# Residual network of gated feed-forward, recurrent mixers, attention and memory cross-attention

A Trainium2 kernel in raw Bass, and a series of changes to it. Each change is traced through the code, then its result is given.

The kernel keeps the residual `x` feature-major in SBUF as eight tiles of 512 columns and runs one opening block, then a device loop of two layers. Each block normalises `x` into a high and a low part, multiplies on PE with weights split the same way (three products per tile), and adds the outcome back to `x`. SP streams the weight chunks through two slots; ACT makes their high part and POOL their low part. Eight PSUM banks hold products and sums of squares, and four `tmp` buffers hold intermediates. The calls on PE, ACT, DVE and POOL are recorded in `Queue`, those that signal with a `Count`, by default on their engine's semaphore; `wait`, `barrier`, `bank_read` and the `end_` names are what order the engines.

## The inputs

The reference program's inputs, by name, type and shape:

~~~text
x: float32 [1, 512, 1024]
norm_mix: float32 [1, 1024]
w_in: float32 [1, 1024, 4104]
ssd_conv_w: float32 [1, 4, 1024]
ssd_conv_b: float32 [1, 1024]
ssd_dt_bias: float32 [1, 8]
ssd_a_log: float32 [1, 8]
ssd_d: float32 [1, 8]
ssd_norm: float32 [1, 512]
lru_conv_w: float32 [1, 4, 512]
lru_conv_b: float32 [1, 512]
lru_wa: float32 [1, 8, 64, 64]
lru_ba: float32 [1, 512]
lru_wx: float32 [1, 8, 64, 64]
lru_bx: float32 [1, 512]
lru_lambda: float32 [1, 512]
w_out: float32 [1, 1536, 1024]
norm_ffn: float32 [1, 1024]
w_gate: float32 [1, 1024, 2816]
w_up: float32 [1, 1024, 2816]
w_down: float32 [1, 2816, 1024]
norm_final: float32 [1024]
mem_2: float32 [1, 256, 1024]
ffn1_pre_g_2: float32 [2, 1024]
ffn1_w_gate_2: float32 [2, 1024, 2816]
ffn1_w_up_2: float32 [2, 1024, 2816]
ffn1_w_down_2: float32 [2, 2816, 1024]
ffn1_post_g_2: float32 [2, 1024]
mix_pre_g_2: float32 [2, 1024]
w_in_2: float32 [2, 1024, 3352]
cmp_pe_2: float32 [2, 2, 32, 64]
cmp_w1_2: float32 [2, 2, 2048, 256]
cmp_w2_2: float32 [2, 2, 256, 64]
nsa_out_g_2: float32 [2, 512]
ret_gn_g_2: float32 [2, 512]
w_out_2: float32 [2, 1024, 1024]
mix_post_g_2: float32 [2, 1024]
xa_pre_g_2: float32 [2, 1024]
xa_mem_g_2: float32 [2, 1024]
xa_wq_2: float32 [2, 1024, 1024]
xa_wk_2: float32 [2, 1024, 1024]
xa_wv_2: float32 [2, 1024, 1024]
xa_wo_2: float32 [2, 1024, 1024]
xa_post_g_2: float32 [2, 1024]
ffn2_pre_g_2: float32 [2, 1024]
ffn2_w_gate_2: float32 [2, 1024, 2816]
ffn2_w_up_2: float32 [2, 1024, 2816]
ffn2_w_down_2: float32 [2, 2816, 1024]
ffn2_post_g_2: float32 [2, 1024]
~~~

## The kernel

This version passes the check below. Parts that the changes do not touch are left out, as marked.

~~~python
import math
from contextlib import contextmanager
import numpy as np
import concourse.bass as bass
from concourse import mybir
F32 = mybir.dt.float32
F32R = mybir.dt.float32r
ACT = mybir.ActivationFunctionType
ALU = mybir.AluOpType
AX_X = mybir.AxisListType.X
ET = mybir.EngineType
P = 128
T = 512
TB = T // P
D = 1024
KT = D // P
MEM = 256
CHUNK = 2048
FF = 2816
FT = FF // P
FPAIR = FT // 2
LAYERS = 2
HEADS = 8
DH = 64
NEG = -1e30
EPS = 1e-6
SSD_EPS = 1e-5
MAIN = (mybir.EngineType.PE, mybir.EngineType.Activation, mybir.EngineType.DVE, mybir.EngineType.Pool)
CONST_COLS = {}
# ... lines 30 to 32 left out
    def add(name, a):
        CONST_COLS[name] = (sum(p.shape[1] for p in parts), a.shape[1])
        parts.append(a.astype(np.float32))
# ... lines 36 to 57 left out
CONSTS = const_table()
CHUNK_DEC = [math.exp(P * math.log(1.0 - 2.0 ** (-5.0 - h))) for h in range(4)]
SLOPES = [2.0 ** -(h + 1) for h in range(HEADS)]
PAR1 = {}
PAR2 = {}
def _cols(table, spec):
    at = 0
    for name, n in spec:
        table[name] = (at, n)
        at += n
    return at
# ... lines 69 to 75 left out
    def __init__(self, sem, loops):
        self.sem, self.loops, self.value = sem, loops, None
class Before:
    def __init__(self, loop, name):
        self.loop, self.name = loop, name
class Chunks:
    def __init__(self, sem, mul, off):
        self.sem, self.mul, self.off = sem, mul, off
class Item:
    def __init__(self, engine, what, count, inc, loops):
        self.engine, self.what, self.count, self.inc, self.loops = engine, what, count, inc, loops
        self.chunks = 0
class Loop:
    def __init__(self, n):
        self.n, self.items, self.var, self.per, self.names = n, [], None, {}, {}
    def before(self, name):
        return Before(self, name)
class Engine:
    def __init__(self, queue, name, handle):
        self.queue, self.name, self.handle, self.latest = queue, name, handle, None
    def wait(self, *counts):
        for c in counts:
            if isinstance(c, (list, tuple)):
                self.wait(*c)
            elif c is not None:
                self.queue.add(Item(self, c, None, 0, tuple(self.queue.loops)))
    def do(self, fn, signal=True, sem=None, inc=1):
        count = Count(sem or self.name, tuple(self.queue.loops)) if signal else None
        self.queue.add(Item(self, fn, count, inc, tuple(self.queue.loops)))
        if sem is None:
            self.latest = count
        return count
class Queue:
    def __init__(self, nc):
        self.nc, self.items, self.loops, self.sems = nc, [[]], [], {}
        self.PE, self.ACT, self.DVE, self.POOL = (Engine(self, n, e) for n, e in (
            ("pe", nc.tensor), ("act", nc.scalar), ("dve", nc.vector), ("pool", nc.gpsimd)))
        self.engines = (self.PE, self.ACT, self.DVE, self.POOL)
    def add(self, item):
        self.items[-1].append(item)
    def sem(self, name):
        if name not in self.sems:
            self.sems[name] = self.nc.alloc_semaphore("s_" + name)
        return self.sems[name]
    @contextmanager
    def loop(self, n):
        l = Loop(n)
        self.add(l)
        self.items.append(l.items)
        self.loops.append(l)
        yield l
        self.items.pop()
        self.loops.pop()
    def barrier(self):
        reached = [e.latest for e in self.engines if e.latest is not None]
        for e in self.engines:
            e.wait(*reached)
# ... lines 133 to 145 left out
    def value(self, wait):
        c, factors = wait.what, {}
        if isinstance(c, Chunks):
            return c.sem, wait.chunks * c.mul + c.off, {l: l.per.get("hi", 0) * c.mul for l in wait.loops}
        back = None
        if isinstance(c, Before):
# ... lines 152 to 163 left out
    def emit(self):
        self.final = {}
        self.number(self.items[0], self.final)
        self.emit_items(self.items[0])
# ... lines 168 to 182 left out
class Kernel:
    def __init__(self, nc, wstream, xT, memT, consts, par1, lru_w, par2, outT):
        self.nc = nc
        self.g = Queue(nc)
# ... lines 187 to 192 left out
    def place_memory(self):
        nc = self.nc
        self.top = (nc.sbuf_base + 63) // 64 * 64
        def put(name, cols, dt=F32, at=None):
            t = nc.alloc_sbuf_tensor_at(name, [P, cols], dt, offset=self.top if at is None else at)
            if at is None:
                self.top += (cols * 4 + 63) // 64 * 64
            return t
# ... lines 201 to 215 left out
        self.bank = [nc.alloc_psum_tensor(f"bank{b}", [P, T], F32) for b in range(8)]
        self.bank_read = [[] for _ in range(8)]
    def arena(self, start, end):
        at = [start]
        def put(name, cols, dt=F32):
            t = self.nc.alloc_sbuf_tensor_at(name, [P, cols], dt, offset=at[0])
            at[0] += (cols * 4 + 31) // 32 * 32
            assert at[0] <= end, (name, at[0] - end)
            return t
        put.at = at
        return put
    def c(self, name, a=0, n=None):
        o, w = CONST_COLS[name]
        return self.consts[:, o + a:o + (w if n is None else a + n)]
    def p1(self, name, a=0, n=1):
        o = PAR1[name][0]
        return self.par1[:, o + a:o + a + n]
    def p2(self, name, a=0, n=1):
        o = PAR2[name][0]
        return self.par2[:, o + a:o + a + n]
    def r(self, a):
        return a() if callable(a) else a
    def act(self, out, in_, func, **kw):
        return self.ACT.do(lambda: self.nc.scalar.activation(self.r(out), self.r(in_), func, **kw))
    def tt(self, out, a, b, op, engine=None):
        e = engine or self.DVE
        return e.do(lambda: e.handle.tensor_tensor(self.r(out), self.r(a), self.r(b), op))
    def ts(self, out, a, s1, op0, s2=None, op1=None):
        if op1 is None:
            return self.DVE.do(lambda: self.nc.vector.tensor_scalar(self.r(out), self.r(a), s1, None, op0))
        return self.DVE.do(lambda: self.nc.vector.tensor_scalar(self.r(out), self.r(a), s1, s2, op0, op1))
    def stt(self, out, a, s, b, op0, op1):
        return self.DVE.do(lambda: self.nc.vector.scalar_tensor_tensor(self.r(out), self.r(a), s, self.r(b), op0, op1))
    def copy(self, out, a):
        return self.DVE.do(lambda: self.nc.vector.tensor_copy(out, a))
    def memset(self, out, value):
        return self.DVE.do(lambda: self.nc.vector.memset(out, value))
    def reciprocal(self, out, a):
        return self.DVE.do(lambda: self.nc.vector.reciprocal(out, a))
    def reduce(self, out, a, op, negate=None):
        return self.DVE.do(lambda: self.nc.vector.tensor_reduce(out, a, AX_X, op, negate=negate))
    def mm(self, out, lhsT, rhs, start, stop, skip=False):
        return self.PE.do(lambda: self.nc.tensor.matmul(out, lhsT, rhs, start=start, stop=stop, skip_group_check=skip),
                          signal=stop)
    def transpose(self, out, in_):
        n = in_.shape[0]
        return self.PE.do(lambda: self.nc.tensor.transpose(out, in_, self.c("ident")[0:n, 0:n]))
    def load(self, out, in_, sem):
        return self.ACT.do(lambda: self.nc.scalar.dma_start(out, self.r(in_)), sem=sem, inc=16)
    def split(self, src, hi, lo, *deps, war=()):
        self.ACT.wait(*deps, *war)
        a = self.act(hi, src, ACT.Copy)
        hif = (lambda: self.r(hi).bitcast(F32))
        self.DVE.wait(a)
        b = self.tt(lo, src, hif, ALU.subtract)
        return [a, b]
    def barrier(self):
        self.g.barrier()
        self.bank_read = [[] for _ in range(8)]
    def split(self, src, hi, lo):
        hi_done = self.act(hi, src, ACT.Copy)
        self.DVE.wait(hi_done)
        lo_done = self.tt(lo, src, lambda: self.r(hi).bitcast(F32), ALU.subtract)
        return [hi_done, lo_done]
    def split_next_chunk(self, slot, products):
        raw, hi, lo = self.raw[slot], self.whi[slot], self.wlo[slot]
        loaded = Chunks(f"raw{slot}", 8, 16 if slot == 0 else 8)
        self.ACT.wait(loaded, products)
        self.ACT.do(lambda: self.nc.scalar.activation(hi[:, :], raw[:, :], ACT.Copy), sem="hi")
        hi_there = Chunks("hi", 1, 0)
        self.POOL.wait(hi_there)
        self.POOL.do(lambda: self.nc.gpsimd.tensor_tensor(lo[:, :], raw[:, :], hi[:, :].bitcast(F32), ALU.subtract), sem="lo")
    def chunk(self, body):
        slot = self.slot
        self.PE.wait(Chunks("hi", 1, -1), Chunks("lo", 1, -1))
        products = yield from body(self.whi[slot], self.wlo[slot])
        self.slot ^= 1
        self.split_next_chunk(slot, products)
    def mm3(self, out, l, r, start, stop, signal=False):
        self.mm(out, l[0], r[0], start, False)
        self.mm(out, l[0], r[1], False, False)
        return self.PE.do(lambda: self.nc.tensor.matmul(out, l[1], r[0], start=False, stop=stop), signal=stop or signal)
    def weights_stationary(self, *args, **kw):
        for _ in self.stationary_steps(*args, **kw):
            pass
    def weights_moving(self, *args, **kw):
        for _ in self.moving_steps(*args, **kw):
            pass
    def stationary_steps(self, banks, acts, nk, evac, k0=0, ktot=None, width=T, ready_k=None):
        ktot = ktot or nk
        part = acts if callable(acts) else (lambda k: [a[:, k * width:(k + 1) * width] for a in acts])
        def body(hi, lo):
            for m in range(2):
                b = banks[m]
                if k0 == 0:
                    self.PE.wait(self.bank_read[b])
                for k in range(nk):
                    ws = [w[:, k * 256 + m * P:k * 256 + m * P + P] for w in (hi, lo)]
                    if ready_k is not None and m == 0:
                        self.PE.wait(ready_k[k0 + k])
                    tile_done = self.mm3(self.bank[b][:, 0:width], ws, part(k0 + k), k0 + k == 0, k0 + k == ktot - 1,
                                         signal=k == nk - 1)
                    if k == 4:
                        self.add_sums_due()
                    if width == T or k % 2:
                        yield
                if k0 + nk == ktot:
                    self.bank_read[b] = [evac(m, b, tile_done)]
            return tile_done
        yield from self.chunk(body)
    def moving_steps(self, acts, c0, n, evac, banks, nblk=TB, width=T, also=None):
        def body(hi, lo):
            if also is not None:
                also(hi, lo)
            for tb in range(nblk):
                b = banks[tb % len(banks)]
                self.PE.wait(self.bank_read[b])
                for k in range(KT):
                    ws = [w[:, k * 256 + c0:k * 256 + c0 + n] for w in (hi, lo)]
                    o = k * width + tb * P
                    tile_done = self.mm3(self.bank[b][:, 0:n], [a[:, o:o + P] for a in acts], ws, k == 0, k == KT - 1)
                    if k % 2:
# ... lines 338 to 341 left out
    def seed_sums(self, b):
        self.PE.wait(self.bank_read[b])
        z = self.c("zeros")
        self.mm(self.bank[b][:, 0:TB], z[:, 0:P], z[:, 0:TB], True, False, skip=True)
    def add_sums(self, sq, b, nblk=TB):
        for tb in range(nblk):
            o = sq[:, tb * P:(tb + 1) * P]
            added = self.PE.do(lambda tb=tb, o=o: self.nc.tensor.matmul(
                self.bank[b][:, tb:tb + 1], o, self.c("ones"), start=False, stop=True, skip_group_check=True),
                signal=tb == nblk - 1)
        return added
    def sum_later(self, sq, b, squared, note):
        self.sums_due.append((sq, b, squared, note))
    def add_sums_due(self):
        for sq, b, squared, note in self.sums_due:
            self.PE.wait(squared)
            note(self.add_sums(sq, b))
        self.sums_due = []
    def squares_of_x(self, made=None):
        self.seed_sums(0)
        added = []
        for k in range(KT):
            t = self.tmp[k % 2]
            self.ACT.wait(made[k] if made else None, added[k - 2] if k >= 2 else None)
            squared = self.act(t[:, :], self.x[:, k * T:(k + 1) * T], ACT.Square)
            self.PE.wait(squared)
            added.append(self.add_sums(t, 0))
        return added[-1]
    def rstd_rows(self, bs, bb, summed, nblk=TB):
        ms, rs = self.stat[:, 0:nblk], self.stat[:, 4:4 + nblk]
        self.DVE.wait(summed)
        mean = self.ts(ms, self.bank[bs][:, 0:nblk], 1.0 / D, ALU.mult, s2=EPS, op1=ALU.add)
        self.bank_read[bs] = [mean]
        self.POOL.wait(mean)
        root = self.tt(rs, ms, self.c("half_neg", 0, nblk), ALU.pow, engine=self.POOL)
        self.PE.wait(root, self.bank_read[bb])
        for tb in range(nblk):
            rows = self.mm(self.bank[bb][:, tb * P:(tb + 1) * P], rs[:, tb:tb + 1].to_broadcast([P, P]), self.c("ident"),
                           tb == 0, True, skip=True)
        return rows
    def norm_to_h(self, bs, bb, summed, gain, src=None, hi=None, lo=None, width=T, nblk=TB):
        src = src or self.x
        hi, lo = hi or self.hhi, lo or self.hlo
        rows = self.rstd_rows(bs, bb, summed, nblk=nblk)
        parts = []
        for k in range(KT):
            t, o = self.tmp[k % 2], slice(k * width, (k + 1) * width)
            self.DVE.wait(rows if k == 0 else None, parts[k - 2] if k >= 2 else None)
            scaled = self.stt(t[:, 0:width], src[:, o], gain(k), self.bank[bb][:, 0:width], ALU.mult, ALU.mult)
            self.ACT.wait(scaled)
            parts.append(self.split(t[:, 0:width], hi[:, o], lo[:, o]))
        self.bank_read[bb] = [scaled]
        return parts
    def feed_forward(self, h_parts, post):
        self.names += 1
        put = self.arena(self.at_big, self.big_end)
        ahi, alo = put(f"ff{self.names}_ahi", FT * T, F32R), put(f"ff{self.names}_alo", FT * T, F32R)
        tmp, g = self.tmp, self.g
        with g.loop(FPAIR) as pair:
            for b in range(4):
                self.bank_read[b] = [pair.before(f"bank{b}")]
            sig, gated = [None, None], [None, None]
            def gate(m, b, tile_done):
                self.ACT.wait(tile_done, pair.before(f"split{m}"))
                sig[m] = self.act(tmp[m][:, :], self.bank[b][:, :], ACT.Tanh, scale=0.5)
                self.DVE.wait(sig[m])
                gated[m] = self.stt(tmp[2 + m][:, :], tmp[m][:, :], 1.0, self.bank[b][:, :], ALU.add, ALU.mult)
                pair.names[f"bank{b}"] = gated[m]
            def up(m, b, tile_done):
                self.DVE.wait(tile_done, gated[m])
                a = self.stt(tmp[m][:, :], tmp[2 + m][:, :], 0.5, self.bank[b][:, :], ALU.mult, ALU.mult)
                pair.names[f"bank{b}"] = a
                at = lambda t: (lambda: t[:, bass.ds(pair.var * (2 * T) + m * T, T)])
                self.ACT.wait(a)
                pair.names[f"split{m}"] = self.split(tmp[m][:, :], at(ahi), at(alo))[1]
            self.weights_stationary([0, 1], [self.hhi, self.hlo], KT, gate, ready_k=h_parts)
            self.weights_stationary([2, 3], [self.hhi, self.hlo], KT, up)
        self.bank_read = [[pair.names[f"bank{b}"]] for b in range(4)] + [[] for _ in range(4)]
        self.PE.wait(pair.names["split1"])
        self.ACT.wait(self.PE.latest)
        self.seed_sums(0)
        with g.loop(2) as half:
            for b in range(4, 8):
                self.bank_read[b] = [half.before(f"bank{b}")]
            for two in range(2):
                def evac(m, b, tile_done, two=two):
                    j = two * 2 + m
                    at = lambda t: (lambda: t[:, bass.ds(half.var * (4 * T) + j * T, T)])
                    half.names[f"bank{b}"] = post(at, j, b, tile_done, half)
                for k0, nk in ((0, 8), (8, 8), (16, 6)):
                    self.weights_stationary([4 + 2 * two, 5 + 2 * two], [ahi, alo], nk, evac, k0=k0, ktot=FT)
            self.add_sums_due()
        for b in range(4, 8):
            self.bank_read[b] = [half.names[f"bank{b}"]]
        return half.names["sum3"]
    def ff_residual(self, at, j, b, tile_done, half):
        xs, t = at(self.x), self.tmp[j % 2]
        self.DVE.wait(tile_done)
        added = self.tt(xs, self.bank[b][:, :], xs, ALU.add)
        self.ACT.wait(added, half.before(f"sum{j + 2}") if j < 2 else half.names[f"sum{j - 2}"])
        squared = self.act(t[:, :], xs, ACT.Square)
        self.sum_later(t, 0, squared, lambda count: half.names.__setitem__(f"sum{j}", count))
        return added
    def ff_keep(self, at, j, b, tile_done, half):
        t = self.tmp[j % 2]
        self.ACT.wait(tile_done)
        self.act(at(self.y), self.bank[b][:, :], ACT.Copy)
        self.ACT.wait(half.before(f"sum{j + 2}") if j < 2 else half.names[f"sum{j - 2}"])
        squared = self.act(t[:, :], self.bank[b][:, :], ACT.Square)
        self.sum_later(t, 0, squared, lambda count: half.names.__setitem__(f"sum{j}", count))
        return squared
    def post_norm(self, gain, factor, y, summed):
        rows = self.rstd_rows(0, 1, summed)
        added = []
        for k in range(KT):
            t, xs = self.tmp[2 + k % 2], self.x[:, k * T:(k + 1) * T]
            self.DVE.wait(rows if k == 0 else None)
            scaled = self.stt(t[:, :], y[:, k * T:(k + 1) * T], gain(k), self.bank[1][:, :], ALU.mult, ALU.mult)
            self.DVE.wait(scaled)
            added.append(self.stt(xs, t[:, :], factor, xs, ALU.mult, ALU.add))
        self.bank_read[1] = [scaled]
        return self.squares_of_x(added)
    def attend(self, units, put, others=iter(()), per_unit=0):
        self.names += 1
        prob = [put(f"att{self.names}_s{i}", T) for i in range(3)]
        probT = [put(f"att{self.names}_p{i}", T) for i in range(2)]
        N = len(units)
        trans_done, pv_done, out_done = {}, {}, {}
        exp_done, trans_kept, weight_done = {}, {}, {}
        for step in range(N + 2):
            if step < N:
                u = units[step]
                n, b, s = u["n"], step % 2, prob[step % 3]
                bias_made = u["make_bias"]() if "make_bias" in u else None
                self.PE.wait(self.bank_read[b])
                scores = self.mm(self.bank[b][:, 0:n], u["q"], u["k"], True, True)
                self.DVE.wait(scores, trans_done.get(step - 3), bias_made)
                if "bias" in u:
                    biased = self.tt(s[:, 0:n], self.bank[b][:, 0:n], u["bias"], ALU.add)
                else:
                    biased = self.stt(s[:, 0:n], u["dist"], u["slope"], self.bank[b][:, 0:n], ALU.mult, ALU.add)
                self.bank_read[b] = [biased]
                st = 32 + 4 * (step % 6)
                neg_max, total, weight = (self.stat[:, st + i:st + i + 1] for i in range(3))
                self.DVE.wait(biased)
                maxed = self.reduce(neg_max, s[:, 0:n], ALU.max, negate=True)
                self.ACT.wait(maxed, out_done.get(step - 6))
                exp_done[step] = self.act(s[:, 0:n], s[:, 0:n], ACT.Exp, bias=neg_max, accum_out=total)
            if 1 <= step < N + 1:
                i = step - 1
                u, n, b, s, p = units[i], units[i]["n"], 2 + i % 2, prob[i % 3], probT[i % 2]
                nb, rows = (n + P - 1) // P, min(n, P)
                self.PE.wait(exp_done[i], self.bank_read[b])
                for kb in range(nb):
                    out, part = self.bank[b][0:rows, kb * P:(kb + 1) * P], s[:, kb * P:kb * P + rows]
                    trans_done[i] = self.PE.do(lambda out=out, part=part: self.nc.tensor.transpose(out, part, self.c("ident")),
                                               signal=kb == nb - 1)
                self.ACT.wait(trans_done[i], pv_done.get(i - 2))
                trans_kept[i] = self.act(p[0:rows, 0:nb * P], self.bank[b][0:rows, 0:nb * P], ACT.Copy)
                self.bank_read[b] = [trans_kept[i]]
                st = 32 + 4 * (i % 6)
# ... lines 503 to 510 left out
            if 2 <= step:
                i = step - 2
                u, n, b, p = units[i], units[i]["n"], 4 + i % 2, probT[i % 2]
                nb, rows = (n + P - 1) // P, min(n, P)
                st = 32 + 4 * (i % 6)
                weight = self.stat[:, st + 2:st + 3]
                self.PE.wait(trans_kept[i], self.bank_read[b])
                for kb in range(nb):
                    pv_done[i] = self.mm(self.bank[b][:, 0:DH], p[0:rows, kb * P:(kb + 1) * P], u["v"](kb), kb == 0, kb == nb - 1)
                self.DVE.wait(pv_done[i], weight_done[i])
                if u.get("add"):
                    self.DVE.wait(u["o_before"]())
                    out_done[i] = self.stt(u["o"], self.bank[b][:, 0:DH], weight, u["o"], ALU.mult, ALU.add)
                else:
                    out_done[i] = self.ts(u["o"], self.bank[b][:, 0:DH], weight, ALU.mult)
                self.bank_read[b] = [out_done[i]]
# ... lines 527 to 532 left out
    def sigmoid_half(self, out, in_, **kw):
        return self.act(out, in_, ACT.Tanh, scale=0.5, **kw)
    def softplus(self, x, u, w, d, one):
# ... lines 536 to 556 left out
        self.DVE.wait(log1p)
        return self.stt(x, x, 0.0, w, ALU.max, ALU.add)
    def conv4(self, out, raw, bank, w, b, tile_done, raw_read, out_read):
        self.ACT.wait(tile_done, raw_read, out_read)
# ... lines 561 to 567 left out
    def out_proj(self, acts, nk, post):
        for pair in range(4):
            banks = [2 + 2 * (pair % 2), 3 + 2 * (pair % 2)]
            def evac(m, b, tile_done, pair=pair):
                return post(pair * 2 + m, b, tile_done)
            for k0 in range(0, nk, 8):
                self.weights_stationary(banks, acts, min(8, nk - k0), evac, k0=k0, ktot=nk)
        self.add_sums_due()
    def proj_keep(self, y, added):
        def post(m, b, tile_done):
            t = self.tmp[m % 2]
            self.ACT.wait(tile_done)
            self.act(y[:, m * T:(m + 1) * T], self.bank[b][:, :], ACT.Copy)
            self.ACT.wait(added[m - 2] if m >= 2 else None)
            squared = self.act(t[:, :], self.bank[b][:, :], ACT.Square)
            self.sum_later(t, 0, squared, added.append)
            return squared
        return post
    def proj_residual(self, added):
        def post(m, b, tile_done):
            xs, t = self.x[:, m * T:(m + 1) * T], self.tmp[m % 2]
            self.DVE.wait(tile_done)
            onto = self.tt(xs, self.bank[b][:, :], xs, ALU.add)
            self.ACT.wait(onto, added[m - 2] if m >= 2 else None)
            squared = self.act(t[:, :], xs, ACT.Square)
            self.sum_later(t, 0, squared, added.append)
            return onto
        return post
    def to_bank(self, dst, scale=1.0):
        def evac(m, b, tile_done):
            self.ACT.wait(tile_done)
            return self.act(dst(m), self.bank[b][:, :], ACT.Copy, scale=scale)
        return evac
# ... lines 601 to 611 left out
    def mixer_one(self, h_parts):
# ... lines 613 to 646 left out
            def evac(tb, b, tile_done, c=c):
                self.ACT.wait(tile_done)
                return self.act(v[:, tb * 512 + c * 256:tb * 512 + c * 256 + 256], self.bank[b][:, 0:256], ACT.Copy)
            self.weights_moving(h, 0, 256, evac, [2, 3, 6, 7])
        used = [None, None]
        for c in range(2):
            self.weights_moving(h, 0, 256, self.silu_tokens(z, c, used), [2, 3, 6, 7])
        self.PE.wait(loaded, self.bank_read[5])
        for tb in range(TB):
            for k in range(KT):
# ... lines 657 to 685 left out
            def keep_gate(m, b, tile_done):
                self.ACT.wait(tile_done, state["made"])
                gate_kept[m] = self.act([gate0, gate1][m][:, :], self.bank[b][:, :], ACT.Copy)
                return gate_kept[m]
# ... lines 690 to 743 left out
        def make_bias(hh):
            if hh not in bias_made:
                bias_made[hh] = self.stt(bias[hh % 2][:, :], self.c("dist"), SLOPES[hh], self.c("lncount"), ALU.mult, ALU.add)
            return bias_made[hh]
# ... lines 748 to 777 left out
        for c in range(TB):
            scaled = self.tt(dta[:, c * 8:c * 8 + 8], dt[:, c * 8:c * 8 + 8], neg_a, ALU.mult)
        self.PE.wait(scaled)
        running = self.mm(self.bank[2][:, 0:32], self.c("tri"), dta[:, :], True, True)
        whole = self.mm(self.bank[3][:, 0:32], self.c("allones"), dta[:, :], True, True)
# ... lines 783 to 798 left out
        for c in range(TB):
            for gi in range(2):
# ... lines 801 to 803 left out
                E, M = self.tmp[gi], self.tmp[2 + gi]
# ... lines 805 to 871 left out
        mean = self.ts(self.stat[:, 8:16], self.stat[:, 0:8], 1.0 / 256, ALU.mult, s2=SSD_EPS, op1=ALU.add)
        self.POOL.wait(mean)
        root = self.tt(self.stat[:, 16:24], self.stat[:, 8:16], self.c("half_neg", 0, 8), ALU.pow, engine=self.POOL)
        self.DVE.wait(root)
# ... lines 876 to 881 left out
        def cat(k):
            src = (self.hhi, self.hlo) if k < 8 else (xhi, xlo)
            return [a[:, (k % 8) * T:(k % 8 + 1) * T] for a in src]
# ... lines 885 to 887 left out
        return added[-1]
    def token_to_cat(self, src, k0, gain):
        for j in range(4):
            b, t = j, self.tmp[j]
# ... lines 892 to 902 left out
    def mixer_two(self, h_parts):
# ... lines 904 to 912 left out
        U = [[put(f"m2_U{kv}{gi}", 264) for gi in range(2)] for kv in range(2)]
        at_qr, NV = self.at_big + 4 * T * 4, 16 * 66 + P - 66
        place = [put, self.arena(at_qr, at_qr + 8 * T * 4)]
        V = [[place[kv](f"m2_V{kv}{n}", NV, dt) for n, dt in enumerate((F32, F32R, F32R))] for kv in range(2)]
# ... lines 917 to 924 left out
        def evac_u(m, b, tile_done):
            self.DVE.wait(tile_done)
            for gi in range(2):
                by_parity = self.bank[b][gi * DH:(gi + 1) * DH, :].rearrange("p (t two) -> p two t", two=2)
                for par in range(2):
                    kept = self.copy(U[m][gi][par * DH:(par + 1) * DH, 0:256], by_parity[:, par, :])
            return kept
# ... lines 932 to 946 left out
        for n in range(2):
            def keys(hi, lo, n=n):
                b = 4 + n
                self.PE.wait(self.bank_read[b])
# ... lines 951 to 960 left out
            def evac(tb, b, tile_done, n=n):
                self.ACT.wait(tile_done)
                return self.act(vtok[n][:, tb * P:(tb + 1) * P], self.bank[b][:, 0:P], ACT.Copy)
            self.weights_moving(h, P, P, evac, [2, 3, 6, 7], also=keys)
        def gates_body(hi, lo):
            t = self.tmp[0]
            self.PE.wait(self.bank_read[0], self.bank_read[1])
# ... lines 968 to 1050 left out
        mean = self.ts(self.stat[:, 4:8], self.stat[:, 0:4], 1.0 / 512, ALU.mult, s2=EPS, op1=ALU.add)
        self.POOL.wait(mean)
        root = self.tt(self.stat[:, 8:12], self.stat[:, 4:8], self.c("half_neg", 0, 4), ALU.pow, engine=self.POOL)
        self.DVE.wait(root)
# ... lines 1055 to 1068 left out
    def others_during_attention(self, h, qr, kr, vr, gr):
# ... lines 1070 to 1074 left out
            def evac(tb, b, tile_done, c=c):
                self.ACT.wait(tile_done)
                return self.act(vr[:, tb * 512 + c * 256:tb * 512 + c * 256 + 256], self.bank[b][:, 0:256], ACT.Copy)
# ... lines 1078 to 1090 left out
        for k in range(KT):
            t = self.tmp[k % 2]
            self.ACT.wait(loaded if k == 0 else None, added[k - 2] if k >= 2 else used[k])
            squared = self.act(t[:, 0:MEM], mem[:, k * MEM:(k + 1) * MEM], ACT.Square)
            self.PE.wait(squared)
# ... lines 1096 to 1100 left out
            def evac(m, b, tile_done, c=c):
                o = (2 * c + m) * MEM
                self.ACT.wait(tile_done)
                return self.act(self.mem_k[:, o:o + MEM], self.bank[b][:, 0:MEM], ACT.Copy)
            yield from self.stationary_steps([6, 7], [mhi, mlo], KT, evac, ready_k=parts, width=MEM)
        for c in range(4):
            def evac(tb, b, tile_done, c=c):
                self.ACT.wait(tile_done)
                return self.act(self.mem_v[:, tb * D + c * 256:tb * D + (c + 1) * 256], self.bank[b][:, 0:256], ACT.Copy)
            yield from self.moving_steps([mhi, mlo], 0, 256, evac, [6, 7], nblk=2, width=MEM)
    def retention(self, qr, kr, vr, gr, mark):
        put = self.arena(mark, self.big_end)
        A = [put(f"m2_A{n}", 512) for n in range(2)]
# ... lines 1114 to 1117 left out
        for c in range(TB):
            a, ktt, oc = A[c % 2], kt[c % 2], o[:, c * 512:(c + 1) * 512]
            b_scores, b_inner, b_cross, b_turn, b_state = c % 2, 2 + c % 2, 4, 5, 6
            def tok(t, hh, c=c):
                return t[:, hh * T + c * P:hh * T + (c + 1) * P]
# ... lines 1123 to 1148 left out
            if c > 0:
                self.DVE.wait(cross, out)
                for hh in range(4):
                    out = self.stt(oc[:, heads[hh]], self.bank[b_cross][:, heads[hh]], self.c("qdec", hh, 1), oc[:, heads[hh]],
                                   ALU.mult, ALU.add)
                self.bank_read[b_cross] = [out]
            if c < TB - 1:
# ... lines 1156 to 1160 left out
                for hh in range(4):
                    so, new = state[:, heads[hh]], self.bank[b_state][:, heads[hh]]
                    if c == 0:
                        state_made = self.ts(so, new, 1.0, ALU.mult)
                    else:
                        state_made = self.stt(so, so, CHUNK_DEC[hh], new, ALU.mult, ALU.add)
                self.bank_read[b_state] = [state_made]
            total = self.stat[:, c * 4:c * 4 + 4]
# ... lines 1169 to 1176 left out
            for hh in range(4):
                squared = self.act(self.tmp[hh][:, 0:P], oc[:, heads[hh]], ACT.Square,
                                   accum_out=self.stat[:, 16 + c * 4 + hh:17 + c * 4 + hh])
        self.DVE.wait(squared)
        var = self.ts(self.stat[:, 32:48], self.stat[:, 16:32], 1.0 / 128, ALU.mult, s2=EPS, op1=ALU.add)
        self.POOL.wait(var)
        root = self.tt(self.stat[:, 48:64], self.stat[:, 32:48], self.c("half_neg", 0, 16), ALU.pow, engine=self.POOL)
        self.DVE.wait(root)
        for c in range(TB):
            for hh in range(4):
                oo = slice(c * 512 + hh * P, c * 512 + (hh + 1) * P)
                self.stt(o[:, oo], o[:, oo], self.stat[:, 48 + c * 4 + hh:49 + c * 4 + hh], gr[:, oo], ALU.mult, ALU.mult)
        self.barrier()
        self.token_to_cat(o, 4, lambda j: self.p2("ret_gn_g", j))
        self.barrier()
    def alias_h(self, name, off, cols, dt=F32):
        return self.nc.alloc_sbuf_tensor_at(name, [P, cols], dt, offset=self.at_h + off * 4)
    def memory_attention(self, h_parts):
        put = self.arena(self.at_big, self.big_end)
        lower = put("xa_q", 8 * T)
# ... lines 1197 to 1200 left out
        for c in range(4):
            self.weights_stationary([4 * (c % 2), 4 * (c % 2) + 1], [self.hhi, self.hlo], KT, self.to_bank(
                lambda m, c=c: qT[:, (2 * c + m) * T:(2 * c + m + 1) * T], 256.0 ** -0.5), ready_k=h_parts)
        self.barrier()
        kept_split, pv_done, turned = [None, None], [None, None], [None, None]
        for hh in range(4):
            p = pt[hh % 2]
            for qb in range(TB):
# ... lines 1209 to 1217 left out
                self.DVE.wait(scores)
                maxed = self.reduce(neg_max, self.bank[b][:, 0:MEM], ALU.max, negate=True)
                self.ACT.wait(maxed, turned[i % 2])
                exped = self.act(ss[:, :], self.bank[b][:, 0:MEM], ACT.Exp, bias=neg_max, accum_out=total)
                self.bank_read[b] = [exped]
                self.DVE.wait(exped)
                inverse = self.reciprocal(total, total)
                self.DVE.wait(inverse)
                normed = self.ts(ss[:, :], ss[:, :], total, ALU.mult)
                self.PE.wait(normed, self.bank_read[bt])
                for kb in range(2):
                    turned[i % 2] = self.transpose(self.bank[bt][:, kb * P:(kb + 1) * P], ss[:, kb * P:(kb + 1) * P])
                to = p[:, :].rearrange("p (k q) -> p k q", k=2)[:, :, qb * P:(qb + 1) * P]
                self.ACT.wait(turned[i % 2], pv_done[hh % 2])
                kept = self.act(to, self.bank[bt][:, 0:MEM].rearrange("p (k q) -> p k q", k=2), ACT.Copy)
                self.bank_read[bt] = [kept]
            for e in range(2):
                b, t, o = 4 + e, self.tmp[e], slice((2 * hh + e) * T, (2 * hh + e + 1) * T)
                self.PE.wait(kept, self.bank_read[b])
                for kb in range(2):
                    ov = kb * D + hh * 256 + e * P
                    product = self.mm(self.bank[b][:, :], v[:, ov:ov + P], p[:, kb * T:(kb + 1) * T], kb == 0, kb == 1)
                self.ACT.wait(product, kept_split[e])
                out = self.act(t[:, :], self.bank[b][:, :], ACT.Copy)
                self.bank_read[b] = [out]
                self.ACT.wait(out)
                kept_split[e] = self.split(t[:, :], self.hhi[:, o], self.hlo[:, o])[1]
            pv_done[hh % 2] = product
        self.barrier()
        y = self.nc.alloc_sbuf_tensor_at("xa_y", [P, KT * T], F32, offset=self.at_big)
        self.seed_sums(0)
        added = []
        self.out_proj([self.hhi, self.hlo], 8, self.proj_keep(y, added))
        return y, added[-1]
    def build(self):
        nc, g = self.nc, self.g
        self.load(self.consts[:, :], self.dram["c"], "const")
        self.load(self.par1[:, :], self.dram["p1"], "const")
        loaded = self.load(self.x[:, :], self.dram["x"], "const")
        for e in g.engines:
            e.wait(loaded)
        self.split_next_chunk(0, None)
        self.split_next_chunk(1, None)
        summed = self.squares_of_x()
        h_parts = self.norm_to_h(0, 1, summed, lambda k: self.p1("norm_mix", k))
        summed = self.mixer_one(h_parts)
        self.barrier()
        h_parts = self.norm_to_h(0, 1, summed, lambda k: self.p1("norm_ffn", k))
        summed = self.feed_forward(h_parts, self.ff_residual)
        rows = self.rstd_rows(0, 1, summed)
        self.DVE.wait(rows)
        for k in range(KT):
            xs = self.x[:, k * T:(k + 1) * T]
            self.stt(xs, xs, self.p1("norm_final", k), self.bank[1][:, :], ALU.mult, ALU.mult)
        self.barrier()
        with g.loop(LAYERS) as layer:
            for e in g.engines:
                e.wait([layer.before("end_" + other.name) for other in g.engines])
            loaded = self.load(self.par2[:, :], lambda: self.dram["p2"][bass.ds(layer.var * P, P), :], "par")
            self.DVE.wait(loaded)
            self.y = self.alias_h("ff_y", 0, KT * T)
            summed = self.squares_of_x()
            h_parts = self.norm_to_h(0, 1, summed, lambda k: self.p2("ffn1_pre_g", k))
            summed = self.feed_forward(h_parts, self.ff_keep)
            summed = self.post_norm(lambda k: self.p2("ffn1_post_g", k), 0.5, self.y, summed)
            self.barrier()
            h_parts = self.norm_to_h(0, 1, summed, lambda k: self.p2("mix_pre_g", k))
            y, summed = self.mixer_two(h_parts)
            summed = self.post_norm(lambda k: self.p2("mix_post_g", k), 1.0, y, summed)
            self.barrier()
            h_parts = self.norm_to_h(0, 1, summed, lambda k: self.p2("xa_pre_g", k))
            y, summed = self.memory_attention(h_parts)
            summed = self.post_norm(lambda k: self.p2("xa_post_g", k), 1.0, y, summed)
            self.barrier()
            h_parts = self.norm_to_h(0, 1, summed, lambda k: self.p2("ffn2_pre_g", k))
            summed = self.feed_forward(h_parts, self.ff_keep)
            self.post_norm(lambda k: self.p2("ffn2_post_g", k), 0.5, self.y, summed)
            for e in g.engines:
                layer.names["end_" + e.name] = e.latest
        g.emit()
        w, count = self.dram["w"], self.dram["w"].shape[0]
        raw = [g.sem("raw0"), g.sem("raw1")]
        for s in range(2):
            nc.sync.dma_start(self.raw[s][:, :], w[s]).then_inc(raw[s], 16)
        with nc.sync.Fori(0, count // 2 - 1) as i:
            for s in range(2):
                nc.sync.wait_ge(g.sem("lo"), i * 2 + (s + 1))
                nc.sync.dma_start(self.raw[s][:, :], w[bass.ds(i * 2 + (2 + s), 1), :, :].rearrange("a p c -> (a p) c")).then_inc(raw[s], 16)
        nc.sync.wait_ge(g.sem("dve"), g.final["dve"])
        stored = g.sem("out")
        nc.sync.dma_start(self.dram["out"], self.x[:, :]).then_inc(stored, 16)
        nc.sync.wait_ge(stored, 16)
def build_program(nc, *args):
    k = Kernel(nc, *args)
    k.build()
    return k
def lay_out(i):
    a = {k: np.asarray(v) for k, v in i.items()}
    chunks = []
    def pad(rows):
        c = np.zeros((P, CHUNK), np.float32)
        c[:, :rows.shape[1]] = rows
        chunks.append(c)
    def cols(w, c0, n=256, k0=0, nk=KT):
        s = w[k0 * P:(k0 + nk) * P, c0:c0 + n].reshape(nk, P, n).transpose(1, 0, 2)
        t = np.zeros((P, nk, 256), np.float32)
        t[:, :, :n] = s
        pad(t.reshape(P, nk * 256))
    def ffn(wg, wu, wd):
        for f in range(FPAIR):
            cols(wg, f * 256)
            cols(wu, f * 256)
        for pair in range(4):
            for k0, nk in ((0, 8), (8, 8), (16, 6)):
                cols(wd, pair * 256, 256, k0, nk)
# ... lines 1333 to 1360 left out
    def vec(v):
        return v.reshape(-1, P).T
    par1 = np.zeros((P, NPAR1), np.float32)
    for name, v in (("norm_mix", vec(a["norm_mix"][0])), ("norm_ffn", vec(a["norm_ffn"][0])),
                    ("ssd_conv_w", np.concatenate([vec(r) for r in a["ssd_conv_w"][0]], 1)),
# ... lines 1366 to 1368 left out
                    ("lru_conv_b", vec(a["lru_conv_b"][0])), ("lru_ba", vec(a["lru_ba"][0])), ("lru_bx", vec(a["lru_bx"][0])),
                    ("lru_lambda", vec(a["lru_lambda"][0])), ("norm_final", vec(a["norm_final"]))):
        o, n = PAR1[name]
        par1[:, o:o + n] = v
    lw = np.zeros((P, 1024 + 64), np.float32)
    for n, name in enumerate(("lru_wa", "lru_wx")):
# ... lines 1375 to 1379 left out
    for l in range(LAYERS):
        q = par2[l * P:(l + 1) * P]
        for name in ("ffn1_pre_g", "ffn1_post_g", "mix_pre_g", "mix_post_g", "xa_pre_g", "xa_mem_g", "xa_post_g",
                     "ffn2_pre_g", "ffn2_post_g", "nsa_out_g", "ret_gn_g"):
            o, n = PAR2[name]
# ... lines 1385 to 1392 left out
    def feature_major(x, n):
        return np.ascontiguousarray(x.reshape(n, KT, P).transpose(2, 1, 0).reshape(P, KT * n))
    return dict(wstream=np.stack(chunks), xT=feature_major(a["x"][0], T), memT=feature_major(a["mem_2"][0], MEM),
                consts=CONSTS, par1=par1, lru_w=lw, par2=par2)
def kernel(**inputs):
# ... lines 1398 to 1401 left out
    args = [nc.dram_tensor(name, a.shape, mybir.dt.from_np(a.dtype), kind="ExternalInput").ap() for name, a in arrays.items()]
    args.append(nc.dram_tensor("outT", (P, KT * T), F32, kind="ExternalOutput").ap())
# ... lines 1404 to 1408 left out
~~~

## The check

Each version is built for the chip and then run in the instruction-level simulator with its race detector on. The run must end, and the outputs must be finite and agree with the reference within bounds. A version can fail by a data race (a PSUM bank conflict among them), a semaphore race, a deadlock, NaN or inf, wrong values, a read of memory that it has not written, or a refusal by the build. The simulator fills memory that was never written with NaN and refuses most reads of bytes that still belong to an earlier tile.

## Change 1, to the kernel above

This one passes the check and is taken as given; some later changes start from it.

~~~diff
--- before.py
+++ after.py
@@ -383,14 +383,17 @@
         src = src or self.x
         hi, lo = hi or self.hhi, lo or self.hlo
         rows = self.rstd_rows(bs, bb, summed, nblk=nblk)
-        parts = []
-        for k in range(KT):
-            t, o = self.tmp[k % 2], slice(k * width, (k + 1) * width)
-            self.DVE.wait(rows if k == 0 else None, parts[k - 2] if k >= 2 else None)
-            scaled = self.stt(t[:, 0:width], src[:, o], gain(k), self.bank[bb][:, 0:width], ALU.mult, ALU.mult)
-            self.ACT.wait(scaled)
-            parts.append(self.split(t[:, 0:width], hi[:, o], lo[:, o]))
-        self.bank_read[bb] = [scaled]
+        parts, scaled = [], []
+        for k in range(KT + 1):
+            if k < KT:
+                t, o = self.tmp[k % 4], slice(k * width, (k + 1) * width)
+                self.DVE.wait(rows if k == 0 else None, parts[k - 4] if k >= 4 else None)
+                scaled.append(self.stt(t[:, 0:width], src[:, o], gain(k), self.bank[bb][:, 0:width], ALU.mult, ALU.mult))
+            if k > 0:
+                t, o = self.tmp[(k - 1) % 4], slice((k - 1) * width, k * width)
+                self.ACT.wait(scaled[k - 1])
+                parts.append(self.split(t[:, 0:width], hi[:, o], lo[:, o]))
+        self.bank_read[bb] = [scaled[-1]]
         return parts
     def feed_forward(self, h_parts, post):
         self.names += 1
~~~

## Change 2, on top of change 1

~~~diff
--- before.py
+++ after.py
@@ -455,14 +455,17 @@
         return squared
     def post_norm(self, gain, factor, y, summed):
         rows = self.rstd_rows(0, 1, summed)
-        added = []
-        for k in range(KT):
-            t, xs = self.tmp[2 + k % 2], self.x[:, k * T:(k + 1) * T]
-            self.DVE.wait(rows if k == 0 else None)
-            scaled = self.stt(t[:, :], y[:, k * T:(k + 1) * T], gain(k), self.bank[1][:, :], ALU.mult, ALU.mult)
-            self.DVE.wait(scaled)
-            added.append(self.stt(xs, t[:, :], factor, xs, ALU.mult, ALU.add))
-        self.bank_read[1] = [scaled]
+        added, scaled = [], []
+        self.DVE.wait(rows)
+        for k in range(KT + 1):
+            if k < KT:
+                scaled.append(self.stt(self.tmp[2 + k % 2][:, :], y[:, k * T:(k + 1) * T], gain(k), self.bank[1][:, :],
+                                       ALU.mult, ALU.mult))
+            if k > 0:
+                xs = self.x[:, (k - 1) * T:k * T]
+                self.DVE.wait(scaled[k - 1])
+                added.append(self.stt(xs, self.tmp[2 + (k - 1) % 2][:, :], factor, xs, ALU.mult, ALU.add))
+        self.bank_read[1] = [scaled[-1]]
         return self.squares_of_x(added)
     def attend(self, units, put, others=iter(()), per_unit=0):
         self.names += 1
@@ -1254,14 +1257,20 @@
         return y, added[-1]
     def build(self):
         nc, g = self.nc, self.g
-        self.load(self.consts[:, :], self.dram["c"], "const")
-        self.load(self.par1[:, :], self.dram["p1"], "const")
-        loaded = self.load(self.x[:, :], self.dram["x"], "const")
-        for e in g.engines:
+        x_loaded = []
+        for n in range(4):
+            if n == 1:
+                self.load(self.consts[:, :], self.dram["c"], "const")
+                loaded = self.load(self.par1[:, :], self.dram["p1"], "const")
+            o = slice(n * 2 * T, (n + 1) * 2 * T)
+            x_loaded += [self.load(self.x[:, o], self.dram["x"][:, o], f"x{n}")] * 2
+        for e in (self.PE, self.DVE, self.POOL):
             e.wait(loaded)
+        summed = self.squares_of_x(x_loaded)
+        self.ACT.wait(loaded)
+        self.DVE.wait(x_loaded)
         self.split_next_chunk(0, None)
         self.split_next_chunk(1, None)
-        summed = self.squares_of_x()
         h_parts = self.norm_to_h(0, 1, summed, lambda k: self.p1("norm_mix", k))
         summed = self.mixer_one(h_parts)
         self.barrier()
@@ -1269,9 +1278,12 @@
         summed = self.feed_forward(h_parts, self.ff_residual)
         rows = self.rstd_rows(0, 1, summed)
         self.DVE.wait(rows)
+        normed = []
         for k in range(KT):
             xs = self.x[:, k * T:(k + 1) * T]
-            self.stt(xs, xs, self.p1("norm_final", k), self.bank[1][:, :], ALU.mult, ALU.mult)
+            normed.append(self.stt(xs, xs, self.p1("norm_final", k), self.bank[1][:, :], ALU.mult, ALU.mult))
+        self.bank_read[1] = [normed[-1]]
+        summed = self.squares_of_x(normed)
         self.barrier()
         with g.loop(LAYERS) as layer:
             for e in g.engines:
@@ -1279,8 +1291,7 @@
             loaded = self.load(self.par2[:, :], lambda: self.dram["p2"][bass.ds(layer.var * P, P), :], "par")
             self.DVE.wait(loaded)
             self.y = self.alias_h("ff_y", 0, KT * T)
-            summed = self.squares_of_x()
-            h_parts = self.norm_to_h(0, 1, summed, lambda k: self.p2("ffn1_pre_g", k))
+            h_parts = self.norm_to_h(0, 1, None, lambda k: self.p2("ffn1_pre_g", k))
             summed = self.feed_forward(h_parts, self.ff_keep)
             summed = self.post_norm(lambda k: self.p2("ffn1_post_g", k), 0.5, self.y, summed)
             self.barrier()
~~~

The change pipelines `post_norm` by one tile, loads `x` in four pieces, and moves the squares at the top of each layer to before the loop. Two things are to be checked: whether each write of `tmp[2]` or `tmp[3]` in `post_norm` is ordered after the `added` instruction that reads it, and whether bank 0 holds the sums of the current `x` whenever a layer begins.

In `post_norm`, after `self.DVE.wait(rows)`, DVE's queue holds `scaled[0]` into `tmp[2]`, `scaled[1]` into `tmp[3]`, a wait for `scaled[0]`, `added[0]` reading `tmp[2]`, and then `scaled[2]`, which writes `self.tmp[2 + k % 2]`, again `tmp[2]`. Let `scaled[0]` raise `s_dve` to n + 1; `scaled[1]` raises it to n + 2 and `added[0]` to n + 3. The last wait before `scaled[2]` asks for n + 1. That count says nothing of `added[0]`, and a place behind it in the queue is issue order, not completion. In the version it starts from, the wait for `scaled[1]` came after `added[0]` in the count and so covered its read.

Bank 0 is filled by `squares_of_x(normed)` before the loop and by `squares_of_x(added)` at each layer's end. The barrier and `end_pe` put both before the next `mean`, so that place holds.

The first call, with `ffn1_post_g`, therefore overwrites `tmp[2]` at k = 2 with no ordering against the addition that reads it: a data race.

Verdict: it fails with a data race.

Result: the version failed with a data race.

~~~text
RaceCondition: Single-core race (core 0)
WRITE(tmp2_63) without proper synchronization with prior op READ(tmp2_63) which is DVE instruction #726, but this WRITE is only synchronized with DVE instructions through #724.
Prior Instruction I-6223 : DVE TensorScalarPtr wait:S[s_dve]>=R[DVE_tmp_6220] out=[dt.float32@x_55_set:[[4096, 128], [1, 512]]] in=[dt.float32@tmp2_63_set:[[512, 128], [1, 512]], 0.5, dt.float32@x_55_set:[[4096, 128], [1, 512]]] op0=AluOpType.mult reverse0=False op1=AluOpType.add reverse1=False apply_transpose=False is_tensor_scalar_addr=False is_scalar_tensor_tensor=True is_tensor_tensor_scan=False negate_second_output=False  update:S[s_dve]++1
[cut]
~~~

## Change 3, on top of change 1

~~~diff
--- before.py
+++ after.py
@@ -455,14 +455,17 @@
         return squared
     def post_norm(self, gain, factor, y, summed):
         rows = self.rstd_rows(0, 1, summed)
-        added = []
-        for k in range(KT):
-            t, xs = self.tmp[2 + k % 2], self.x[:, k * T:(k + 1) * T]
-            self.DVE.wait(rows if k == 0 else None)
-            scaled = self.stt(t[:, :], y[:, k * T:(k + 1) * T], gain(k), self.bank[1][:, :], ALU.mult, ALU.mult)
-            self.DVE.wait(scaled)
-            added.append(self.stt(xs, t[:, :], factor, xs, ALU.mult, ALU.add))
-        self.bank_read[1] = [scaled]
+        added, scaled = [], []
+        self.DVE.wait(rows)
+        for k in range(KT + 1):
+            if k < KT:
+                ys = y[:, k * T:(k + 1) * T]
+                scaled.append(self.stt(ys, ys, gain(k), self.bank[1][:, :], ALU.mult, ALU.mult))
+            if k > 0:
+                before = slice((k - 1) * T, k * T)
+                self.DVE.wait(scaled[k - 1])
+                added.append(self.stt(self.x[:, before], y[:, before], factor, self.x[:, before], ALU.mult, ALU.add))
+        self.bank_read[1] = [scaled[-1]]
         return self.squares_of_x(added)
     def attend(self, units, put, others=iter(()), per_unit=0):
         self.names += 1
@@ -1269,9 +1272,12 @@
         summed = self.feed_forward(h_parts, self.ff_residual)
         rows = self.rstd_rows(0, 1, summed)
         self.DVE.wait(rows)
+        normed = []
         for k in range(KT):
             xs = self.x[:, k * T:(k + 1) * T]
-            self.stt(xs, xs, self.p1("norm_final", k), self.bank[1][:, :], ALU.mult, ALU.mult)
+            normed.append(self.stt(xs, xs, self.p1("norm_final", k), self.bank[1][:, :], ALU.mult, ALU.mult))
+        self.bank_read[1] = [normed[-1]]
+        summed = self.squares_of_x(normed)
         self.barrier()
         with g.loop(LAYERS) as layer:
             for e in g.engines:
@@ -1279,8 +1285,7 @@
             loaded = self.load(self.par2[:, :], lambda: self.dram["p2"][bass.ds(layer.var * P, P), :], "par")
             self.DVE.wait(loaded)
             self.y = self.alias_h("ff_y", 0, KT * T)
-            summed = self.squares_of_x()
-            h_parts = self.norm_to_h(0, 1, summed, lambda k: self.p2("ffn1_pre_g", k))
+            h_parts = self.norm_to_h(0, 1, None, lambda k: self.p2("ffn1_pre_g", k))
             summed = self.feed_forward(h_parts, self.ff_keep)
             summed = self.post_norm(lambda k: self.p2("ffn1_post_g", k), 0.5, self.y, summed)
             self.barrier()
~~~

`post_norm` now scales `y` in place, one tile ahead of the addition, and the layer's opening squares move to before the loop, with `None` passed to `norm_to_h`. Two things are to be checked: whether bank 0 holds complete sums of the current `x` when each layer's `rstd_rows` reads it, and whether each addition to `x` waits for the `y` slice that it reads.

`squares_of_x(normed)` seeds bank 0 with zeros and adds eight tiles, each squared only after its `normed[k]`. The barrier then makes DVE wait for PE's latest count, `added[7]`. No printed instruction between it and trip 0's `mean` touches `x` or bank 0; the layer's first load goes to `par2`. On trip 1 the previous layer has ended with `post_norm`, whose `squares_of_x(added)` squares each slice after its last addition, and DVE has waited for `end_pe`, that call's `added[7]`. `None` therefore drops a wait that the loop top already gives. The same waits end PE's reads of `tmp[0]` and `tmp[1]` before `norm_to_h` writes them.

In `post_norm`, trip k queues `scaled[k]` on slice k of `y`, then waits for the count of `scaled[k - 1]`, then queues the addition reading slice k - 1. Eight disjoint slices are each scaled once, so no scaling overwrites a slice that an addition still needs. ACT's Copies into `y` precede the squares behind `summed`, and DVE waits for `rows` before scaling.

Verdict: it passes the check.

Result: the version passed the check.

## Change 4, on top of change 3

~~~diff
--- before.py
+++ after.py
@@ -1257,14 +1257,20 @@
         return y, added[-1]
     def build(self):
         nc, g = self.nc, self.g
-        self.load(self.consts[:, :], self.dram["c"], "const")
-        self.load(self.par1[:, :], self.dram["p1"], "const")
-        loaded = self.load(self.x[:, :], self.dram["x"], "const")
-        for e in g.engines:
+        x_loaded = []
+        for n in range(4):
+            if n == 1:
+                self.load(self.consts[:, :], self.dram["c"], "const")
+                loaded = self.load(self.par1[:, :], self.dram["p1"], "const")
+            o = slice(n * 2 * T, (n + 1) * 2 * T)
+            x_loaded += [self.load(self.x[:, o], self.dram["x"][:, o], f"x{n}")] * 2
+        for e in (self.PE, self.DVE, self.POOL):
             e.wait(loaded)
+        summed = self.squares_of_x(x_loaded)
+        self.ACT.wait(loaded)
+        self.DVE.wait(x_loaded)
         self.split_next_chunk(0, None)
         self.split_next_chunk(1, None)
-        summed = self.squares_of_x()
         h_parts = self.norm_to_h(0, 1, summed, lambda k: self.p1("norm_mix", k))
         summed = self.mixer_one(h_parts)
         self.barrier()
~~~

The opening load of `x` is split into four pieces with their own semaphores, and `squares_of_x` now runs before ACT waits for the constants and before the first weight splits. Two things are to be checked: whether every ACT and DVE read of `x` follows the `x{n}` load of its piece, and whether the wait on `loaded` covers both transfers counted on `const` before their data is read.

`x` has 8 × 512 = 4096 columns, and each piece has 1024, two tiles. Piece n has its own semaphore with one transfer, and `x_loaded` lists each count twice, so entry k belongs to piece k // 2. `squares_of_x` makes ACT wait for `made[k]` before it squares tile k. DVE first reads `x` in the scalings of `norm_to_h`, behind `self.DVE.wait(x_loaded)`, whose list `wait` flattens into all the counts.

`consts` and `par1` are the two transfers counted in `loaded`, 16 each on `const`, so `loaded` stands for 32. The DMA page of the Trainium skill says that only a full increment shows that the data has landed; 32 needs both. PE reads `zeros` and `ones`, POOL `half_neg` and DVE the gains only after this wait. ACT passes `squares_of_x` first, where it reads `x` and writes `tmp`, and waits for `loaded` before anything else.

In `squares_of_x` ACT waits for loads and PE sums, and PE for `loaded` and ACT squares. None waits for `hi` or `lo`, so the later weight splits close no circle.

Verdict: it passes the check.

Result: the version passed the check.

## Change 5, on top of change 1

~~~diff
--- before.py
+++ after.py
@@ -1254,14 +1254,20 @@
         return y, added[-1]
     def build(self):
         nc, g = self.nc, self.g
-        self.load(self.consts[:, :], self.dram["c"], "const")
-        self.load(self.par1[:, :], self.dram["p1"], "const")
-        loaded = self.load(self.x[:, :], self.dram["x"], "const")
-        for e in g.engines:
+        x_loaded = []
+        for n in range(4):
+            if n == 1:
+                self.load(self.consts[:, :], self.dram["c"], "const")
+                loaded = self.load(self.par1[:, :], self.dram["p1"], "const")
+            o = slice(n * 2 * T, (n + 1) * 2 * T)
+            x_loaded += [self.load(self.x[:, o], self.dram["x"][:, o], f"x{n}")] * 2
+        for e in (self.PE, self.DVE, self.POOL):
             e.wait(loaded)
+        summed = self.squares_of_x(x_loaded)
+        self.ACT.wait(loaded)
+        self.DVE.wait(x_loaded)
         self.split_next_chunk(0, None)
         self.split_next_chunk(1, None)
-        summed = self.squares_of_x()
         h_parts = self.norm_to_h(0, 1, summed, lambda k: self.p1("norm_mix", k))
         summed = self.mixer_one(h_parts)
         self.barrier()
@@ -1269,9 +1275,12 @@
         summed = self.feed_forward(h_parts, self.ff_residual)
         rows = self.rstd_rows(0, 1, summed)
         self.DVE.wait(rows)
+        normed = []
         for k in range(KT):
             xs = self.x[:, k * T:(k + 1) * T]
-            self.stt(xs, xs, self.p1("norm_final", k), self.bank[1][:, :], ALU.mult, ALU.mult)
+            normed.append(self.stt(xs, xs, self.p1("norm_final", k), self.bank[1][:, :], ALU.mult, ALU.mult))
+        self.bank_read[1] = [normed[-1]]
+        summed = self.squares_of_x(normed)
         self.barrier()
         with g.loop(LAYERS) as layer:
             for e in g.engines:
~~~

The opening load of `x` is split into four pieces squared as they arrive, and squares of `x` are also summed after the final norm, before the layer loop. Two things are to be checked: whether each reader of `x`, `consts` and `par1` waits for the loads it needs, and whether the loop's own `squares_of_x` can safely reuse `tmp[0]`, `tmp[1]` and bank 0.

Two transfers, `consts` and `par1`, count 16 each on `const`, and `loaded` is the second, 32. PE, DVE and POOL wait for it before `squares_of_x`, where PE reads `zeros` and `ones`; POOL's `half_neg` and DVE's gains come later still. ACT waits after that call, in which its instructions read only `x`. Entry k of `x_loaded` is the count of piece k // 2, the 1024 columns holding tile k, and ACT waits for it before the square. `self.DVE.wait(x_loaded)` precedes the scalings that read `x`.

Before the loop, each square waits for its `normed[k]`, and tiles 6 and 7 are the last in `tmp[0]` and `tmp[1]`. The count `added[7]` of PE's last read is PE's latest at the barrier, which ACT and PE both pass before trip 0's own squares. On trip 1 both wait for `end_pe`, `added[7]` of the call closing `post_norm`. Each call starts with `seed_sums(0)`, a `start` True matmul of zeros over columns 0 to 3, the four that `add_sums` adds to, so the unread earlier sums are replaced by 0.

Verdict: it passes the check.

Result: the version passed the check.

## Change 6, to the kernel above

~~~diff
--- before.py
+++ after.py
@@ -1276,8 +1276,7 @@
             loaded = self.load(self.par2[:, :], lambda: self.dram["p2"][bass.ds(layer.var * P, P), :], "par")
             self.DVE.wait(loaded)
             self.y = self.alias_h("ff_y", 0, KT * T)
-            summed = self.squares_of_x()
-            h_parts = self.norm_to_h(0, 1, summed, lambda k: self.p2("ffn1_pre_g", k))
+            h_parts = self.norm_to_h(0, 1, None, lambda k: self.p2("ffn1_pre_g", k))
             summed = self.feed_forward(h_parts, self.ff_keep)
             summed = self.post_norm(lambda k: self.p2("ffn1_post_g", k), 0.5, self.y, summed)
             self.barrier()
~~~

The call of `squares_of_x` at the top of each layer is removed, and `norm_to_h` receives `None` in place of its count. Two things are to be checked: whether bank 0 holds the sums of squares of `x` as it stands when the first layer begins, and whether the `end_pe` wait orders the read in `rstd_rows` after the previous layer's last sums.

During the opening block, `ff_residual` squares each tile of `x` after the feed-forward addition, and PE accumulates S, the sums for that `x`, in columns 0 to 3 of bank 0. `rstd_rows(0, 1, summed)` turns S into a factor r and writes its rows to bank 1. The `norm_final` loop then replaces every tile in place by x · g · r. It writes `x` on DVE and leaves bank 0 alone. The barrier follows, and trip 0 calls `norm_to_h` with no fresh squares.

`mean` on trip 0 therefore reads S, the sums of the unnormalised `x`. The scaling applies r a second time, where the factor should come from the mean square of x · g · r. `gate` passes its product through Tanh, so the wrong scale changes the feed-forward output nonlinearly, and `post_norm` cannot cancel it.

DVE has waited for all engines at the barrier, and on trip 1 for `end_pe`, the last count of the sums that `post_norm` makes. Ordering holds there; on trip 0 the ordered data is finite but belongs to an older `x`, so the values are wrong.

Verdict: it gives wrong values.

Result: the version gave wrong values.

~~~text
output 0 (1, 512, 1024): relative error 1.769e-01 (under 2e-2 is asked for); farthest at (0, 2, 474): -10.941682815551758 for 9.57451057434082
~~~
